# A change to a kernel

A Trainium2 kernel in raw Bass. Each change is traced through the code before it is run; then its result is given, and at the end why.

## The inputs

From the reference program:

~~~python
D_MODEL = 1024
BATCH = 1
SEQ = 512
DEPTH = 2
MIX_WIDTH = 2 * D_MODEL
RET_WIDTH = MIX_WIDTH // 4
SSD_WIDTH = MIX_WIDTH // 2
FOX_WIDTH = MIX_WIDTH // 4
RET_HEAD_DIM = 128
RET_HEADS = RET_WIDTH // RET_HEAD_DIM
SSD_HEAD_DIM = 64
SSD_HEADS = SSD_WIDTH // SSD_HEAD_DIM
SSD_GROUPS = 2
SSD_STATE = 128
CONV_K = 4
CONV_DIM = SSD_WIDTH + 2 * SSD_GROUPS * SSD_STATE
FOX_HEAD_DIM = 64
FOX_HEADS = FOX_WIDTH // FOX_HEAD_DIM
CHUNK = 128
Q_BLOCK = 128
ROPE_BASE = 10000.0
EPS = 1e-6
IN_SIZES = (RET_WIDTH, RET_WIDTH, RET_WIDTH, RET_WIDTH,
            CONV_DIM, SSD_HEADS, SSD_WIDTH,
            FOX_WIDTH, FOX_WIDTH, FOX_WIDTH, FOX_WIDTH,
            FOX_HEADS)
N_IN = sum(IN_SIZES)
IN_OFFSETS = tuple(int(v) for v in np.cumsum(IN_SIZES)[:-1])
D_MIX = D_MODEL
D_FF = 2816
NSA_HEADS = 8
NSA_KV_GROUPS = 2
NSA_HEAD_DIM = 64
NSA_GROUP_SIZE = NSA_HEADS // NSA_KV_GROUPS
NSA_OUT = NSA_HEADS * NSA_HEAD_DIM
NSA_KV_DIM = NSA_KV_GROUPS * NSA_HEAD_DIM
def setup_inputs(seed=0):
    out = dict(first_inputs(seed))
    for name, value in second_inputs(seed + 1).items():
        if name != "x":
            out[name + "_2"] = value
    return out
def setup_inputs(seed=0):
    import zlib
    import numpy as np
    out = dict(_drawn_inputs(seed))
    spreads = {}
    factors = {'norm_g': 5.457,
     'conv_b': 6.82,
     'd_skip': 114.6,
     'ssd_norm_g': 8.0,
     'b_forget': 3.563,
     'final_g': 2.686,
     'cmp_pe_2': 5.096,
     'gla_wa2_2': 3.189,
     'gla_ba_2': 8.0,
     'gla_norm_g_2': 7.535}
    for name, (base, spread) in spreads.items():
        noise = np.random.default_rng([zlib.crc32(name.encode()), seed]).standard_normal(out[name].shape)
        drawn = base * np.exp(spread * noise) if base else spread * noise
        out[name] = __import__('jax').numpy.asarray(drawn.astype(out[name].dtype))
    for name, factor in factors.items():
        out[name] = (out[name] * factor).astype(out[name].dtype)
    return out
~~~

## The kernel

This version passes the check below. Parts that the changes do not touch are left out, as marked.

~~~python
from contextlib import ExitStack
import numpy as np
import concourse.bass as bass
from concourse import mybir
from concourse.alu_op_type import AluOpType as ALU
F32 = mybir.dt.float32
F32R = mybir.dt.float32r
I32 = mybir.dt.int32
ACT = mybir.ActivationFunctionType
AX = mybir.AxisListType
P = 128
T = 512
NT = T // P
D = 1024
KD = D // P
DEPTH = 2
UC = 256
UNIT = KD * UC
SLOTS = 2
# ... lines 20 to 26 left out
FH, FD = 8, 64
# ... lines 28 to 30 left out
NH, NG, HD = 8, 2, 64
# ... lines 32 to 50 left out
def split3(ap, a):
    return ap.rearrange("p (a b) -> p a b", a=a)
# ... lines 53 to 56 left out
class Stream:
    def __init__(self, loaded, high, low):
        self.loaded, self.high, self.low = loaded, high, low
        self.units, self.freed = [], []
        self.sent = self.rounded = self.lowered = 0
    def add(self, source, n, sem, value):
        self.units.append((source, n))
        self.freed.append((sem, value))
        return len(self.units) - 1
    def send(self, sp, raw, upto):
        while self.sent < min(upto, len(self.units)):
            u = self.sent
            source, n = self.units[u]
            if u >= SLOTS:
                sp.wait_ge(self.low, u - SLOTS + 1)
            sp.dma_start(raw[:, u % SLOTS, 0:n], source).then_inc(self.loaded[u % SLOTS], 16)
            self.sent += 1
    def round(self, eng, op, raw, parts, upto):
        while self.rounded < min(upto, len(self.units)):
            u = self.rounded
            n = self.units[u][1]
            eng.wait_ge(self.loaded[u % SLOTS], 16 * (u // SLOTS + 1))
            if u >= SLOTS:
                eng.wait_ge(*self.freed[u - SLOTS])
            op(parts[:, u % SLOTS, 0, 0:n], raw[:, u % SLOTS, 0:n]).then_inc(self.high, 1)
            self.rounded += 1
    def lower(self, pool, raw, parts, upto):
        while self.lowered < min(upto, len(self.units)):
            u = self.lowered
            n = self.units[u][1]
            pool.wait_ge(self.high, u + 1)
            pool.tensor_tensor(parts[:, u % SLOTS, 1, 0:n], raw[:, u % SLOTS, 0:n],
                               parts[:, u % SLOTS, 0, 0:n].bitcast(F32), ALU.subtract).then_inc(self.low, 1)
            self.lowered += 1
def build(nc, dr, out):
    ctx = ExitStack()
    with ctx:
# ... lines 94 to 97 left out
        def sem(name):
            s = holder[0].enter_context(nc.semaphore(name))
            scope.append(s)
            return s
# ... lines 102 to 110 left out
        PS = ctx.enter_context(nc.psum_tensor("PS", [P, 8, 512], F32))
        x_all = sb("x_all", KD * T)
        xs_all = sb("x_parts", 2 * KD * T, F32R)
        w_raw = sb("w_raw", SLOTS * UNIT)
        w_parts = sb("w_parts", 2 * SLOTS * UNIT, F32R)
# ... lines 116 to 120 left out
        RAW = split3(w_raw[:, :], SLOTS)
        WP = w_parts[:, :].rearrange("p (s a n) -> p s a n", s=SLOTS, a=2)
# ... lines 123 to 133 left out
        class Arena:
            def __init__(self, name, n):
                phase[0].close()
                phase[0] = ExitStack()
                self.n, self.at = n, 0
                self.t = sb(f"{name}_buffers", n, stack=phase[0])
# ... lines 140 to 156 left out
            holder[0].close()
            holder[0] = ctx
            scope.clear()
        def chain(eng, s):
            n = [0]
            def link(ins):
                n[0] += 1
                ins.then_inc(s, 1)
                eng.wait_ge(s, n[0])
            return link
        begin_phase()
        s_in, s_x = sem("inputs_loaded"), sem("x_loaded")
        s_vc = sem("setup_vector_step")
        s_red = sem("angles_reduced")
        s_sin = sem("sines_ready")
        COS, SIN = spec[:, C1N:C1N + T], spec[:, C1N + T:C1N + 2 * T]
        first = ExitStack()
        m_all = sb("m_all", 16 * T, stack=first)
        mod = sb("mod", 40, stack=first)
        silu_c = mod[:, 32:40]
        F8 = sb("F8", T, stack=first)
        small = sb("small", 516, stack=first)
        M = split3(m_all[:, :], 16)
# ... lines 180 to 209 stand in the diff
            ang, k, r, r2, g = (ar.take(T) for _ in range(5))
            @block.sync
            def _(sp):
                sp.dma_start(cst[:, :], dr["c0"]).then_inc(s_in, 16)
                sp.dma_start(posi, dr["pos"]).then_inc(s_in, 16)
                sp.dma_start(silu_c, dr["c"]).then_inc(s_in, 16)
                sp.dma_start(spec[:, 0:C1N], dr["c1"]).then_inc(s_in, 16)
                ss.load(sp, range(0, NEARLY, 2))
                sp.dma_start(x_all[:, :], dr["x"]).then_inc(s_x, 16)
                sp.wait_ge(s_x, 16)
            @block.tensor
            def _(pe):
                pe.wait_ge(s_sin, 1)
                for u in range(NEARLY):
                    ss.tensor(pe, u)
            @block.vector
            def _(dve):
                link = chain(dve, s_vc)
                dve.wait_ge(s_in, 64)
                link(dve.tensor_copy(ang, posi))
                link(dve.tensor_scalar(ang, ang, const("freq"), None, ALU.mult))
                link(dve.tensor_scalar(k, ang, float(1 / (2 * np.pi)), 12582912.0, ALU.mult, ALU.add))
                link(dve.tensor_scalar(k, k, 12582912.0, None, ALU.subtract))
# ... lines 233 to 245 left out
                ss.vector(dve)
            @block.scalar
            def _(act):
                ss.load(act, (1, 3))
# ... lines 250 to 254 left out
                ss.load(act, (5, 7))
        end_phase()
        def of_layer(name, l, *ix):
            t = dr[name][bass.ds(l, 1)]
# ... lines 259 to 261 left out
        def column_sum(pe, bank, tiles, ready, base=0):
            for n, t in enumerate(tiles):
                pe.wait_ge(ready, base + n + 1)
                last = pe.matmul(PS[:, bank, :], ones, t, start=(n == 0), stop=(n == len(tiles) - 1))
            return last
        class Project:
            def __init__(self, stream, projected, evacuated):
                self.stream, self.projected, self.evacuated = stream, projected, evacuated
                self.jobs = []
            def feature_major(self, source, ncols, tiles, ktiles=KD):
                u = self.stream.add(source, ktiles * ncols, self.projected, len(self.jobs) + len(tiles))
# ... lines 273 to 276 left out
            def token_major(self, source, ncols):
                u = self.stream.add(source, KD * ncols, self.projected, len(self.jobs) + NT)
# ... lines 279 to 282 left out
            def run(self, pe, j, part, ready=None):
# ... lines 284 to 287 left out
                w = [WP[:, u % SLOTS, a, 0:kt * ncols].rearrange("p (k n) -> p k n", k=kt) for a in range(2)]
                for k in range(kt):
                    if ready is not None:
                        pe.wait_ge(ready, k + 1)
                    for n, (a, b) in enumerate(((0, 0), (0, 1), (1, 0))):
                        start, stop = k == 0 and n == 0, k == kt - 1 and n == 2
                        if kind == "f":
                            last = pe.matmul(PS[0:m, j % 2, :], w[a][:, k, c:c + m], part(b, k),
                                             start=start, stop=stop)
                        else:
                            last = pe.matmul(PS[:, j % 2, 0:m], part(a, k)[:, c * P:(c + 1) * P], w[b][:, k, :],
                                             start=start, stop=stop)
                last.then_inc(self.projected, 1)
            def after(self, j, act):
                u = self.jobs[j][0] if j >= 0 else -1
                if j + 1 == len(self.jobs) or self.jobs[j + 1][0] != u:
                    self.stream.round(act, act.copy, RAW, WP, u + 1 + SLOTS)
        tokens = lambda a, k: XS[:, a, k, :]
        class Attention:
            def __init__(self, name, heads, q, kf, vf, rows, buf):
                self.heads, self.q, self.kf, self.vf, self.rows = heads, q, kf, vf, rows
                self.steps = NT * heads
                (self.scored, self.smax, self.prob, self.turned, self.copied, self.weighted,
                 self.taken) = (sem(f"{name}_{x}") for x in (
# ... lines 312 to 326 stand in the diff
                for t in range(i + 1):
                    last = pe.transpose(PS[:, 6 + s % 2, t * P:(t + 1) * P],
# ... lines 329 to 343 stand in the diff
                    self.turn(pe, s)
                    if s + 2 < self.steps:
# ... lines 346 to 355 stand in the diff
                    act.activation(self.p[:, s % 2, 0:n], self.sm[:, s % 2, 0:n], ACT.Exp,
                                   bias=self.nm[:, s:s + 1], scale=-1.0,
# ... lines 358 to 364 stand in the diff
                    dve.tensor_tensor_reduce(self.sm[:, s % 2, 0:n], PS[:, 4 + s % 2, 0:n],
# ... lines 366 to 372 stand in the diff
                    dve.tensor_copy(self.pt[:, s % 2, 0:n], PS[:, 6 + s % 2, 0:n]).then_inc(self.copied, 1)
                maximum(0)
                for s in range(self.steps):
                    if s + 1 < self.steps:
# ... lines 377 to 384 stand in the diff
            projected, evacuated = sem("projected"), sem("evacuated")
            proj = Project(stream, projected, evacuated)
            drl = lambda name, *ix: of_layer(name, l, *ix)
            ada_of = lambda u: dr["w_ada"][bass.ds(l * 12 + u, 1)].rearrange("a p n -> (a p) n")
            two = [(0, P), (P, P)]
            wu = lambda i: drl("w_in", i)
            J = {}
            J["rq"] = [proj.feature_major(wu(i), UC, two) for i in (0, 1)][0]
            J["rk"] = [proj.feature_major(wu(i), UC, two) for i in (2, 3)][0]
            J["rg"] = [proj.feature_major(wu(i), UC, two) for i in (4, 5)][0]
            J["rv"] = [proj.token_major(wu(i), UC) for i in (6, 7)][0]
            end_r = len(stream.units)
            J["dtf"] = proj.feature_major(drl("w_dtf"), P, [(0, P)])
            J["bc"] = [proj.feature_major(wu(i), UC, two) for i in (8, 9)][0]
            J["xs"] = [proj.feature_major(wu(i), UC, two) for i in range(10, 14)][0]
            J["z"] = [proj.token_major(wu(i), UC) for i in range(14, 18)][0]
            end_s = len(stream.units)
            J["fq"] = [proj.feature_major(wu(i), UC, two) for i in (18, 19)][0]
            J["fk"] = [proj.feature_major(wu(i), UC, two) for i in (20, 21)][0]
            J["fv"] = [proj.token_major(wu(i), UC) for i in (22, 23)][0]
            J["fg"] = [proj.token_major(wu(i), UC) for i in (24, 25)][0]
            end_f = len(stream.units)
            J["out"] = [proj.feature_major(drl("w_out", i), P, [(0, P)], ktiles=16) for i in range(8)][0]
# ... lines 408 to 421 left out
            with nc.Block() as block:
# ... lines 423 to 425 left out
                def _(sp):
                    sp.dma_start(par[:, 0:P1N], drl("par1")).then_inc(s_par, 16)
                    stream.send(sp, RAW, SLOTS)
                @block.gpsimd
                def _(pool):
                    stream.lower(pool, RAW, WP, SLOTS)
# ... lines 432 to 435 left out
                def _(act):
# ... lines 437 to 440 left out
                    stream.round(act, act.copy, RAW, WP, SLOTS)
                @block.vector
                def _(dve):
                    link = chain(dve, s_dv)
                    dve.wait_ge(s_par, 16)
                    link(dve.tensor_tensor(msb[:, 0:16], raw_mod, p1("b_ada")[:, 0:16], ALU.add))
                    link(dve.scalar_tensor_tensor(amul, msb[:, 8:16], 1.0, p1("norm_g"), ALU.add, ALU.mult))
                    dve.wait_ge(s_rms, 1)
                    link(dve.reciprocal(rstd[:, :], rms))
# ... lines 450 to 468 left out
            with nc.Block() as block:
# ... lines 470 to 478 left out
                gate = split3(m_all[:, 4 * T:12 * T], 2)
                H = lambda k: M[:, (12 + k) % 16, :]
                jq, jg, jv = J["rq"], J["rg"], J["rv"]
                nj = J["dtf"]
                @block.sync
                def _(sp):
                    for n in range(2):
                        sp.dma_start(gate[:, n, 0:UNIT], ada_of(NEARLY + n)).then_inc(s_gl[n], 16)
                    stream.send(sp, RAW, 4)
                    for n in range(2, NADA - NEARLY):
                        sp.wait_ge(s_gu, n - 1)
                        sp.dma_start(gate[:, n % 2, 0:UNIT], ada_of(NEARLY + n)).then_inc(s_gl[n % 2], 16)
                        stream.send(sp, RAW, 4 + n - 1)
                    stream.send(sp, RAW, end_r + 2 * SLOTS)
                @block.gpsimd
                def _(pool):
                    stream.lower(pool, RAW, WP, end_r + SLOTS)
                @block.tensor
                def _(pe):
                    for j in range(nj):
                        proj.run(pe, j, tokens, s_hl if j == 0 else None)
                        if j in (5, 7, 11, 15):
                            n = (5, 7, 11, 15).index(j)
                            pe.wait_ge(s_gl[n % 2], 16 * (n // 2 + 1))
                            modulation(pe, NEARLY + n, split3(gate[:, n % 2, 0:UNIT], KD)).then_inc(s_gu, 1)
# ... lines 504 to 548 left out
                def _(act):
# ... lines 550 to 556 left out
                    for j in range(nj):
# ... lines 558 to 569 left out
                        else:
                            u, t = divmod(j - jv, NT)
# ... lines 572 to 582 left out
                def _(dve):
# ... lines 584 to 602 left out
                    dve.wait_ge(s_gu, NADA - NEARLY)
# ... lines 604 to 649 left out
            with nc.Block() as block:
# ... lines 651 to 661 left out
                zu = [split3(t, NT) for t in (m_all[:, 8 * T:10 * T], m_all[:, 10 * T:12 * T],
# ... lines 663 to 665 left out
                seg = split3(m_all[:, 12 * T:16 * T], 2)
# ... lines 667 to 673 left out
                Ft = F8[0:FH, :]
# ... lines 675 to 678 left out
                def _(sp):
                    sp.dma_start(sel[0:SH, :], dr["sel"]).then_inc(s_sel, 16)
                    stream.send(sp, RAW, end_s + 2 * SLOTS)
                @block.gpsimd
                def _(pool):
                    pool.memset(pre[:, :, 0:3], 0.0).then_inc(s_pad, 1)
                    stream.lower(pool, RAW, WP, end_s + SLOTS)
                @block.tensor
                def _(pe):
# ... lines 688 to 704 left out
                    for c in range(NT):
                        for b in range(c + 1):
                            last = pe.matmul(PS[0:FH, 6, c * P:(c + 1) * P], lg[:, b, 16:24],
# ... lines 708 to 792 left out
                def _(act):
                    def evacuate(j):
# ... lines 795 to 806 left out
                        else:
                            u, t = divmod(j - jz, NT)
# ... lines 809 to 832 left out
                    act.copy(Ft, PS[0:FH, 6, :]).then_inc(s_smt, 1)
# ... lines 834 to 879 left out
                def _(dve):
# ... lines 881 to 889 left out
                    link(dve.reciprocal(w1, w1))
# ... lines 891 to 922 left out
                    for n in range(4, 12):
                        convolve(n)
                        if n < 8:
                            h = n - 4
                            link(dve.reciprocal(M[:, 12 + h, :], M[:, 12 + h, :]))
# ... lines 928 to 970 left out
                    for s in range(8):
                        c, g = steps[s]
                        if g == 0:
                            scale_x(c)
                            if c < NT - 1:
                                state_input(c)
                        weigh(s)
                        combine(s)
                    dve.wait_ge(evacuated, je)
                    for c in range(NT):
                        for u in range(4):
                            yu = xt[:, c, u * UC:(u + 1) * UC]
                            last = dve.tensor_tensor(yu, yu, zu[u][:, c, :], ALU.mult)
                        last.then_inc(s_yz, 1)
                    dve.wait_ge(s_yz, NT)
                    dve.wait_ge(s_r2, 1)
                    link(dve.reciprocal(rst, rst))
                    for c in range(NT):
                        dve.tensor_scalar(xt[:, c, :], xt[:, c, :], rst[:, c:c + 1], None, ALU.mult).then_inc(s_yn, 1)
            s_aug = sem("fox_bias_rows_loaded")
            s_fb = sem("fox_bias_rows_ready")
            s_fv = sem("fox_vector_step")
# ... lines 993 to 998 stand in the diff
                v, fg = split3(ar.take(4 * T), 4), split3(ar.take(4 * T), 4)
                rinv = ar.take(FH)
                buf = (split3(ar.take(2 * T), 2), split3(ar.take(2 * T), 2), split3(ar.take(2 * T), 2),
                       ar.take(32), ar.take(32))
                att = Attention("fox", FH, q, lambda h: k[:, h, :],
                                lambda h, t: v[:, t, h * FD:(h + 1) * FD], 104, buf)
                jq, jk, jv, jg, je = J["fq"], J["fk"], J["fv"], J["fg"], J["out"]
                @block.sync
# ... lines 1007 to 1013 stand in the diff
                @block.tensor
# ... lines 1015 to 1026 stand in the diff
                            last = pe.transpose(PS[:, 2 + f % 2, i * P:(i + 1) * P], fg[:, i, f * P:(f + 1) * P], ident)
                        last.then_inc(s_ft, 1)
                @block.scalar
                def _(act):
                    for j in range(jq, je):
                        proj.after(j - 1, act)
                        act.wait_ge(projected, j + 1)
                        b = PS[:, j % 2, :]
                        if j < jv:
                            dst, h = (q, j - jq) if j < jk else (k, j - jk)
                            act.copy(dst[0:64, 2 * h, :], b[0:64, :])
                            act.copy(dst[0:64, 2 * h + 1, :], b[64:128, :]).then_inc(evacuated, 1)
                        elif j < jg:
                            u, t = divmod(j - jv, NT)
                            act.copy(v[:, t, u * UC:(u + 1) * UC], b[:, 0:UC]).then_inc(evacuated, 1)
                        else:
                            u, t = divmod(j - jg, NT)
                            act.activation(fg[:, t, u * UC:(u + 1) * UC], b[:, 0:UC], ACT.Silu).then_inc(evacuated, 1)
                    proj.after(je - 1, act)
# ... lines 1046 to 1051 stand in the diff
                    link = chain(dve, s_fv)
                    dve.wait_ge(s_aug, 32)
# ... lines 1054 to 1081 stand in the diff
                @block.tensor
                def _(pe):
# ... lines 1084 to 1092 stand in the diff
                        act.copy(xs16[:, k, :], M[:, k, :]).then_inc(s_mh, 1)
                    for m in range(KD):
                        proj.after(J["out"] + m, act)
                @block.vector
                def _(dve):
                    for k in range(16):
                        dve.wait_ge(s_mh, k + 1)
                        dve.tensor_tensor(low16[:, k, :], M[:, k, :], xs16[:, k, :].bitcast(F32),
                                          ALU.subtract).then_inc(s_ml, 1)
                    for m in range(KD):
                        j = J["out"] + m
# ... lines 1104 to 1110 stand in the diff
        rstd_all = sb("rstd", T)
        class Ahead:
            def __init__(self, name, source):
                self.source = source
                self.loaded, self.high, self.low = (sem(f"{name}_{x}") for x in ("loaded", "rounded", "split"))
            def sync(self, sp):
                sp.dma_start(RAW[:, 0, :], self.source).then_inc(self.loaded, 16)
            def scalar(self, act):
                act.wait_ge(self.loaded, 16)
                act.copy(WP[:, 0, 0, :], RAW[:, 0, :]).then_inc(self.high, 1)
            def gpsimd(self, pool):
                pool.wait_ge(self.high, 1)
                pool.tensor_tensor(WP[:, 0, 1, :], RAW[:, 0, :], WP[:, 0, 0, :].bitcast(F32),
                                   ALU.subtract).then_inc(self.low, 1)
        begin_phase()
        s_g, s_sq, s_ss, s_rms, s_rc, s_xn, s_xh, s_xl = (sem(f"final_{x}") for x in (
            "gain_loaded", "squared", "square_sum", "rms", "reciprocal", "normed", "rounded", "split"))
        ahead = Ahead("first_ffn_unit", dr["w_gu"][0])
        ar = Arena("between", KD * T + T + KD)
        with nc.Block() as block:
            sq = split3(ar.take(KD * T), KD)
            rms = ar.take(T)
            gain = ar.take(KD)
            @block.sync
            def _(sp):
                sp.dma_start(gain, dr["final_g"]).then_inc(s_g, 16)
                sp.dma_start(spec[:, 0:C2N], dr["c2"]).then_inc(s_g, 16)
# ... lines 1138 to 1155 left out
            def _(dve):
                dve.wait_ge(s_rms, 1)
                dve.reciprocal(rms, rms).then_inc(s_rc, 1)
# ... lines 1159 to 1169 left out
        class LayerNorm:
            def __init__(self, name, sq, acc, ready, base, gain, bias):
                self.sq, self.acc, self.rstd, self.ready, self.base = sq, acc, rstd_all[:, :], ready, base
                self.gain, self.bias = gain, bias
                (self.tiles, self.sum, self.centred, self.squared, self.added, self.std, self.inv, self.scaled,
                 self.done, self.high, self.low) = (sem(f"{name}_{x}") for x in (
                     "tiles_added", "sum", "centred", "squared", "square_added", "deviation", "inverse", "scaled", "normed",
                     "rounded", "split"))
            def tensor(self, pe):
                column_sum(pe, 6, [self.acc], self.tiles, KD).then_inc(self.sum, 1)
                for k in range(KD):
                    pe.wait_ge(self.squared, k + 1)
                    pe.matmul(PS[:, 7, :], ones, self.sq[:, k % 2, :], start=(k == 0),
                              stop=(k == KD - 1)).then_inc(self.added, 1)
# ... lines 1184 to 1204 left out
            def vector(self, dve):
                dve.wait_ge(self.sum, 1)
                for k in range(KD):
                    dve.scalar_tensor_tensor(X[:, k, :], PS[:, 6, :], -1.0 / D, X[:, k, :],
                                             ALU.mult, ALU.add).then_inc(self.centred, 1)
                dve.wait_ge(self.std, 1)
                dve.reciprocal(self.rstd, self.rstd).then_inc(self.inv, 1)
                dve.wait_ge(self.inv, 1)
                dve.wait_ge(self.squared, KD)
# ... lines 1214 to 1222 left out
        def feed_forward(l, half, s_par, after, before=None):
# ... lines 1224 to 1237 left out
            gu = lambda u: dr["w_gu"][bass.ds(l * (2 * KF) + (u + half * KF), 1)].rearrange("a p n -> (a p) n")
            dn = dr["w_d"][bass.ds(l, 1)]
            flat = lambda t: t.rearrange("p a t -> p (a t)")
            with nc.Block() as block:
                @block.sync
                def _(sp):
                    if half == 0:
                        sp.dma_start(par[:, 0:P2N], dr["par2"][bass.ds(l, 1)].rearrange("a p n -> (a p) n")).then_inc(s_par, 16)
                    sp.sem_inc(s_lo, 3)
                    sp.sem_inc(s_ld[0], 16)
                    sp.dma_start(RAW[:, 1, :], gu(1)).then_inc(s_ld[1], 16)
                    with sp.Fori(1, KH) as i:
                        for b in range(2):
                            sp.wait_ge(s_lo, i * 2 + (b + 1))
                            sp.dma_start(RAW[:, b, :], gu(i * 2 + b)).then_inc(s_ld[b], 16)
                    with sp.Fori(0, KD) as m:
                        for b in range(2):
                            sp.wait_ge(s_lo, m * 2 + (KF + b + 1))
                            sp.dma_start(RAW[:, b, 0:DN], dn[:, half, bass.ds(m, 1), :, b * DN:(b + 1) * DN]
# ... lines 1257 to 1260 left out
                def _(pool):
                    def lower(b, n, count):
                        pool.wait_ge(s_hi, count)
                        pool.tensor_tensor(WP[:, b, 1, 0:n], RAW[:, b, 0:n], WP[:, b, 0, 0:n].bitcast(F32),
# ... lines 1265 to 1327 left out
                def _(dve):
                    def high(b, n, count, used):
                        dve.wait_ge(s_ld[b], count)
                        dve.wait_ge(s_u, used)
                        dve.tensor_copy(WP[:, b, 0, 0:n], RAW[:, b, 0:n]).then_inc(s_hi, 1)
# ... lines 1333 to 1374 left out
        def mixer_streams(l):
            stream = Stream([sem(f"mix_weights_loaded_{i}") for i in range(SLOTS)], sem("mix_weights_rounded"),
# ... lines 1377 to 1382 left out
            J = {}
# ... lines 1384 to 1387 left out
            end_c = len(stream.units)
            J["u"] = proj.feature_major(wu(4), UC, two)
            J["gr"] = proj.feature_major(wu(6), UC, two)
            end_1 = len(stream.units)
# ... lines 1392 to 1395 left out
            end_2 = len(stream.units)
            J["out"] = [proj.feature_major(drl("w_out2", i), UC, two) for i in range(4)][0]
            return stream, projected, evacuated, proj, J, end_c, end_1, end_2
        class MixerAhead:
            def __init__(self, stream):
                self.stream = stream
            def sync(self, sp):
                self.stream.send(sp, RAW, SLOTS)
            def scalar(self, act):
                self.stream.round(act, act.copy, RAW, WP, SLOTS)
            def gpsimd(self, pool):
                self.stream.lower(pool, RAW, WP, SLOTS)
        def mix_tokens(l, streams, after, before):
# ... lines 1409 to 1465 left out
            with nc.Block() as block:
# ... lines 1467 to 1470 left out
                def _(sp):
                    sp.dma_start(w1[0:64].rearrange("p v l e -> p (v l e)"), drl("w_c1")).then_inc(s_mw, 16)
                    sp.dma_start(sw, drl("w_small")).then_inc(s_mw, 16)
                    stream.send(sp, RAW, end_c + 2 * SLOTS)
                @block.gpsimd
                def _(pool):
                    pool.memset(vbd, 0.0).then_inc(s_zc, 1)
                    pool.memset(kc_[0:64], 0.0).then_inc(s_zc, 1)
                    stream.lower(pool, RAW, WP, end_c + SLOTS)
                @block.tensor
                def _(pe):
# ... lines 1482 to 1485 left out
                    for v in range(2):
                        for l_ in range(CB):
                            a, r = divmod(l_, CS)
# ... lines 1489 to 1535 left out
            with nc.Block() as block:
# ... lines 1537 to 1545 left out
                ss = ar.take(32)
# ... lines 1547 to 1550 left out
                def _(sp):
                    stream.send(sp, RAW, end_1 + 2 * SLOTS)
                @block.gpsimd
                def _(pool):
# ... lines 1555 to 1560 left out
                    stream.lower(pool, RAW, WP, end_1)
# ... lines 1562 to 1577 left out
                    stream.lower(pool, RAW, WP, end_1 + SLOTS)
# ... lines 1579 to 1633 left out
                def _(act):
# ... lines 1635 to 1667 left out
                    act.activation(ss[0:64, :], ss[0:64, :], ACT.Sqrt, bias=EPS, scale=1.0 / GV).then_inc(s_r, 1)
                @block.vector
                def _(dve):
# ... lines 1671 to 1678 left out
                    link(dve.reciprocal(one, one))
# ... lines 1680 to 1718 left out
                    dve.tensor_reduce(ss[0:64, :], osq.rearrange("p c (h v) -> p (c h) v", h=GH), AX.X,
                                      ALU.add).then_inc(s_s2, 1)
                    dve.wait_ge(s_r, 1)
                    link(dve.reciprocal(ss[0:64, :], ss[0:64, :]))
                    o3 = oa.rearrange("p c (h v) -> p (c h) v", h=GH)
                    dve.tensor_tensor(o3, o3, spread(ss[0:64, :], GV), ALU.mult).then_inc(s_n, 1)
# ... lines 1725 to 1728 left out
            s_cs, s_cd, s_ce, s_cn, s_cv, s_ct, s_ctc, s_co, s_cf = (sem("cmpatt_" + x) for x in (
                "scored", "shifted", "exp", "normed", "vector_step", "turned", "turned_copied", "weighted", "added"))
# ... lines 1731 to 1733 left out
            with nc.Block() as block:
                q = split3(ar.take(NH * T), NH)
# ... lines 1736 to 1743 left out
                mx, den, coef = ar.take(8), ar.take(8), ar.take(8)
                tmp = ar.take(T)
                glT = tmp[0:24, :]
                att = [Attention(n, NH, q, (lambda w: lambda h: kk[:, w, h // 4, :])(w),
                                 (lambda w: lambda h, t: v[:, t, w * P + (h // 4) * HD:w * P + (h // 4 + 1) * HD])(w),
                                 64, buf) for w, n in enumerate(("selected", "window"))]
                jl, jq, jk, jv, je = J["gl"], J["nq"], J["k"], J["v"], J["out"]
                @block.sync
                def _(sp):
                    stream.send(sp, RAW, end_2 + 2 * SLOTS)
                @block.gpsimd
                def _(pool):
                    stream.lower(pool, RAW, WP, end_2 + SLOTS)
                @block.tensor
                def _(pe):
                    for j in range(jl, jk):
                        proj.run(pe, j, tokens)
                        if j == jq:
                            pe.wait_ge(evacuated, jq)
# ... lines 1763 to 1767 left out
                    for i in range(NT):
                        if i >= 2:
                            pe.wait_ge(s_cd, i - 1)
                        for h in range(NH):
# ... lines 1772 to 1797 left out
                    for a in att:
# ... lines 1799 to 1809 left out
                def _(act):
                    def evacuate_heads(j):
# ... lines 1812 to 1814 left out
                        if j < jq:
                            ins = act.activation(glT, bk[0:24, :], ACT.Sigmoid)
                        elif j < jv:
                            d = (lambda h: q[0:64, 2 * (j - jq) + h, :]) if j < jk else (lambda h: kk[0:64, j - jk, h, :])
# ... lines 1819 to 1835 left out
                    for a in att:
# ... lines 1837 to 1841 left out
                def _(dve):
# ... lines 1843 to 1846 left out
                    add = split3(const("cmpadd", C2, spec), 4)
                    keep = split3(const("cmpmul", C2, spec), 4)
                    for i in range(NT):
                        dve.wait_ge(s_cs, i + 1)
                        p3 = split3(pc[:, i, :], NH)
                        link(dve.tensor_tensor(p3, split3(PS[:, 4 + i % 2, 0:256], NH), repeat(add[:, i, :], NH), ALU.add))
                        link(dve.tensor_reduce(mx, p3, AX.X, ALU.max))
                        dve.tensor_tensor(p3, p3, spread(mx, 32), ALU.subtract).then_inc(s_cd, 1)
                        dve.wait_ge(s_cd, i + 1)
                    for i in range(NT):
                        dve.wait_ge(s_ce, i + 1)
                        p3 = split3(pc[:, i, :], NH)
                        link(dve.tensor_tensor(p3, p3, repeat(keep[:, i, :], NH), ALU.mult))
                        link(dve.tensor_reduce(den, p3, AX.X, ALU.add))
                        link(dve.tensor_scalar(den, den, 1e-30, None, ALU.max))
                        link(dve.reciprocal(den, den))
                        dve.tensor_tensor(p3, p3, spread(den, 32), ALU.mult).then_inc(s_cn, 1)
                        dve.wait_ge(s_cn, i + 1)
                    for i in range(NT):
                        dve.wait_ge(s_co, i + 1)
                        dve.wait_ge(s_gc, 1)
                        dve.tensor_tensor(split3(otok[:, i, :], NH), split3(PS[:, 2 + i % 2, :], NH),
# ... lines 1869 to 1882 stand in the diff
                    for w in range(2):
                        att[w].vector(dve, finish_of(w))
                    dve.sem_inc(s_os, 1)
            s_mh, s_ml = sem("mix_rounded"), sem("mix_split")
            ar = Arena("mix_output", 3 * T)
            with nc.Block() as block:
                sq, acc = split3(ar.take(2 * T), 2), ar.take(T)
                ln = LayerNorm("mix_norm", sq, acc, evacuated, J["out"], p2("ln_g")[:, 8:16], p2("ln_b")[:, 8:16])
                @block.sync
                def _(sp):
                    stream.send(sp, RAW, len(stream.units))
                    sp.wait_ge(stream.low, len(stream.units))
                    after.sync(sp)
                @block.gpsimd
                def _(pool):
                    stream.lower(pool, RAW, WP, len(stream.units))
                    after.gpsimd(pool)
                @block.tensor
                def _(pe):
                    for j in range(J["out"], J["out"] + KD):
                        proj.run(pe, j, tokens, s_ml if j == J["out"] else None)
                    ln.tensor(pe)
                @block.scalar
# ... lines 1906 to 1914 left out
                def _(dve):
                    for k in range(KD):
                        dve.wait_ge(s_mh, k + 1)
                        dve.tensor_tensor(XS[:, 1, k, :], M[:, k, :], XS[:, 0, k, :].bitcast(F32),
                                          ALU.subtract).then_inc(s_ml, 1)
# ... lines 1920 to 1931 left out
        def second_layer(l):
            s_par = sem("parameters2_loaded")
            first_of = lambda u: dr["w_gu"][bass.ds(l * (2 * KF) + u, 1)].rearrange("a p n -> (a p) n")
# ... lines 1935 to 1946 left out
def constants():
# ... lines 1948 to 1966 left out
    for n, w in enumerate((2, 4, 8, 16)):
        a, r = divmod(n, 2)
# ... lines 1969 to 1977 left out
    aug_q, aug_k = np.zeros((40, FH, T), f), np.zeros((40, FH, T), f)
    for h in range(FH):
# ... lines 1980 to 1982 left out
def layout(a):
    def units(w, cols, n):
        L, K, _ = w.shape
        w = w[:, :, cols].reshape(L, K // P, P, len(cols) // n, n)
        return np.ascontiguousarray(w.transpose(0, 3, 2, 1, 4)).reshape(L, len(cols) // n, P, -1)
    def padded(w, cols):
        w = np.concatenate([w[:, :, cols], np.zeros((DEPTH, D, P - len(cols)), np.float32)], axis=2)
        return units(w, np.arange(P), P)[:, 0]
# ... lines 1991 to 1999 left out
    ada = units(a["w_ada"], r(0, 3072), UC).reshape(DEPTH * 12, P, UNIT)
    d = dict(w_ada=np.concatenate([ada, np.zeros((8, P, UNIT), np.float32)]), w_in=units(a["w_in"], cols, UC),
             w_dtf=padded(a["w_in"], np.concatenate([r(dt, 16), r(fr, 8)])),
             w_out=units(a["w_out"], r(0, D), P))
# ... lines 2004 to 2016 left out
    d["w_in2"] = units(w, cols, UC)
    d["w_ga"] = padded(w, r(ga, 16))
    d["w_gl"] = padded(w, r(gl, 24))
    d["w_out2"] = units(a["w_out_2"], r(0, D), UC)
    wg, wu = (a[n].reshape(2 * DEPTH, D, FF) for n in ("ffn_wg_2", "ffn_wu_2"))
    gu = np.stack([units(wg, r(0, FF), P), units(wu, r(0, FF), P)], axis=3)
    d["w_gu"] = np.concatenate([gu.reshape(2 * DEPTH * KF, P, 2 * D), np.zeros((1, P, 2 * D), np.float32)])
    d["w_d"] = units(a["ffn_wd_2"].reshape(2 * DEPTH, FF, D), r(0, D), P).reshape(DEPTH, 2, KD, P, FF)
# ... lines 2025 to 2028 left out
    for n in range(4):
        t, q = divmod(n, 2)
# ... lines 2031 to 2037 left out
def kernel(**inputs):
# ... lines 2039 to 2043 left out
    dr = {k: nc.dram_tensor(f"in_{k}", v.shape, mybir.dt.from_np(v.dtype), kind="ExternalInput").ap()
          for k, v in arrays.items()}
    out = nc.dram_tensor("out", (P, KD * T), F32, kind="ExternalOutput").ap()
    build(nc, dr, out)
# ... lines 2048 to 2050 left out
~~~

## The check

Each version is built for the chip and then run in the instruction-level simulator with its race detector on. The run must end, and the outputs must be finite and agree with the reference within bounds. A version can fail by a data race, a semaphore race, a deadlock, NaN or inf, wrong values, a read of memory that it has not written, or a refusal by the build. The simulator fills memory that was never written with NaN and refuses most reads of bytes that still belong to an earlier tile.

## Change 1, to the kernel above

~~~diff
--- before.py
+++ after.py
@@ -180,30 +180,32 @@
         raw_mod = small[:, 500:516]
         NADA, NEARLY = 12, 8
         ada = split3(m_all[:, :], 4)
-        def modulation(pe, u, w):
+        def modulation(pe, u, w, bank=7):
             for j in range(2):
                 c = 2 * u + j
                 for k in range(KD):
-                    last = pe.matmul(PS[:, 7, c:c + 1], w[:, k, j * P:(j + 1) * P],
+                    last = pe.matmul(PS[:, bank, c:c + 1], w[:, k, j * P:(j + 1) * P],
                                      silu_c[:, k:k + 1], start=(k == 0), stop=(k == KD - 1))
             return last
         class ShiftAndScale:
-            def __init__(self, name, source):
-                self.source = source
-                self.loaded = [sem(f"{name}_loaded_{i}") for i in range(4)]
+            def __init__(self, name, source, ring, bank):
+                self.source, self.ring, self.bank = source, ring, bank
+                self.loaded = [sem(f"{name}_loaded_{i}") for i in range(len(ring))]
                 self.used, self.taken = sem(f"{name}_used"), sem(f"{name}_taken")
             def load(self, eng, units):
+                n = len(self.ring)
                 for u in units:
-                    if u >= 4:
-                        eng.wait_ge(self.used, u - 3)
-                    eng.dma_start(ada[:, u % 4, :], self.source(u)).then_inc(self.loaded[u % 4], 16)
+                    if u >= n:
+                        eng.wait_ge(self.used, u - n + 1)
+                    eng.dma_start(self.ring[u % n], self.source(u)).then_inc(self.loaded[u % n], 16)
             def tensor(self, pe, u):
-                pe.wait_ge(self.loaded[u % 4], 16 * (u // 4 + 1))
-                modulation(pe, u, split3(ada[:, u % 4, :], KD)).then_inc(self.used, 1)
+                n = len(self.ring)
+                pe.wait_ge(self.loaded[u % n], 16 * (u // n + 1))
+                modulation(pe, u, split3(self.ring[u % n], KD), self.bank).then_inc(self.used, 1)
             def vector(self, dve):
                 dve.wait_ge(self.used, NEARLY)
-                dve.tensor_copy(raw_mod, PS[:, 7, 0:16]).then_inc(self.taken, 1)
-        ss = ShiftAndScale("first_ada", lambda u: dr["w_ada"][u])
+                dve.tensor_copy(raw_mod, PS[:, self.bank, 0:16]).then_inc(self.taken, 1)
+        ss = ShiftAndScale("first_ada", lambda u: dr["w_ada"][u], [ada[:, i, :] for i in range(4)], 7)
         ar = Arena("setup", 6 * T)
         with nc.Block() as block:
             posi = ar.take(T).bitcast(I32)
@@ -312,15 +314,18 @@
                      "scored", "max_taken", "probabilities", "turned", "turned_copied", "weighted",
                      "output_taken"))
                 self.sm, self.p, self.pt, self.nm, self.rs = buf
+            def place(self, s):
+                o, h = divmod(s, self.heads)
+                return o, NT - 1 - o, h
             def score(self, pe, s):
-                i, h = divmod(s, self.heads)
+                _, i, h = self.place(s)
                 n = (i + 1) * P
                 if s >= 2:
                     pe.wait_ge(self.smax, s - 1)
                 pe.matmul(PS[:, 4 + s % 2, 0:n], self.q[0:self.rows, h, i * P:(i + 1) * P],
                           self.kf(h)[0:self.rows, 0:n], start=True, stop=True).then_inc(self.scored, 1)
             def turn(self, pe, s):
-                i = s // self.heads
+                _, i, _ = self.place(s)
                 pe.wait_ge(self.prob, s + 1)
                 if s >= 2:
                     pe.wait_ge(self.copied, s - 1)
@@ -329,15 +334,15 @@
                                         self.p[:, s % 2, t * P:(t + 1) * P], ident)
                 last.then_inc(self.turned, 1)
             def weigh(self, pe, s):
-                i, h = divmod(s, self.heads)
+                o, i, h = self.place(s)
                 pe.wait_ge(self.copied, s + 1)
-                if h == 0 and i >= 2:
-                    pe.wait_ge(self.taken, i - 1)
+                if h == 0 and o >= 2:
+                    pe.wait_ge(self.taken, o - 1)
                 for t in range(i + 1):
                     last = pe.matmul(PS[:, i % 2, h * FD:(h + 1) * FD], self.pt[:, s % 2, t * P:(t + 1) * P],
                                      self.vf(h, t), start=(t == 0), stop=(t == i))
                 last.then_inc(self.weighted, 1)
-            def tensor(self, pe):
+            def tensor(self, pe, extra=None, ss=None):
                 self.score(pe, 0)
                 self.score(pe, 1)
                 for s in range(self.steps):
@@ -346,10 +351,12 @@
                         self.score(pe, s + 2)
                     if s >= 1:
                         self.weigh(pe, s - 1)
+                    if extra and s in extra:
+                        ss.tensor(pe, extra[s])
                 self.weigh(pe, self.steps - 1)
             def scalar(self, act):
                 for s in range(self.steps):
-                    n = (s // self.heads + 1) * P
+                    n = (NT - s // self.heads) * P
                     act.wait_ge(self.smax, s + 1)
                     if s >= 2:
                         act.wait_ge(self.turned, s - 1)
@@ -358,7 +365,7 @@
                                    accum_out=self.rs[:, s:s + 1]).then_inc(self.prob, 1)
             def vector(self, dve, finish):
                 def maximum(s):
-                    n = (s // self.heads + 1) * P
+                    n = (NT - s // self.heads) * P
                     dve.wait_ge(self.scored, s + 1)
                     if s >= 2:
                         dve.wait_ge(self.prob, s - 1)
@@ -366,7 +373,7 @@
                                              const("causal")[:, T - n:T], -(FD ** -0.5), 3.0e38,
                                              ALU.add, ALU.min, self.nm[:, s:s + 1]).then_inc(self.smax, 1)
                 def copy(s):
-                    n = (s // self.heads + 1) * P
+                    n = (NT - s // self.heads) * P
                     dve.wait_ge(self.turned, s + 1)
                     if s >= 2:
                         dve.wait_ge(self.weighted, s - 1)
@@ -377,8 +384,8 @@
                         maximum(s + 1)
                     copy(s)
                     if s % self.heads == 1 and s > self.heads:
-                        finish(s // self.heads - 1)
-                finish(NT - 1)
+                        finish(s // self.heads - 1, NT - s // self.heads)
+                finish(NT - 1, 0)
         def first_layer(l):
             stream = Stream([sem(f"weights_loaded_{i}") for i in range(SLOTS)], sem("weights_rounded"),
                             sem("weights_lowered"))
@@ -993,6 +1000,7 @@
             s_fx = sem("fox_tile_ready")
             s_ft = sem("fox_output_turned")
             s_fe = sem("fox_output_copied")
+            ss = ShiftAndScale("ada", lambda u: ada_of(NADA + u), [m_all[:, 12 * T:16 * T]], 3)
             ar = Arena("fox", 15500)
             with nc.Block() as block:
                 q, k = split3(ar.take(FH * T), FH), split3(ar.take(FH * T), FH)
@@ -1007,7 +1015,11 @@
                 def _(sp):
                     sp.dma_start(q[64:104, :, :], dr["aug_q"].rearrange("p (h t) -> p h t", h=FH)).then_inc(s_aug, 16)
                     sp.dma_start(k[64:104, :, :], dr["aug_k"].rearrange("p (h t) -> p h t", h=FH)).then_inc(s_aug, 16)
+                    for n in range(4):
+                        ss.load(sp, (n,))
+                        stream.send(sp, RAW, end_s + 2 * SLOTS + 2 * n + 2)
                     stream.send(sp, RAW, end_f + 2 * SLOTS)
+                    ss.load(sp, range(4, NEARLY))
                 @block.gpsimd
                 def _(pool):
                     stream.lower(pool, RAW, WP, end_f + SLOTS)
@@ -1015,12 +1027,15 @@
                 def _(pe):
                     for j in range(jq, je):
                         proj.run(pe, j, tokens)
+                        if j in (jq + 3, jq + 7, jq + 15, jq + 19):
+                            ss.tensor(pe, (jq + 3, jq + 7, jq + 15, jq + 19).index(j))
                     pe.wait_ge(evacuated, je)
                     pe.wait_ge(s_fb, 2)
-                    att.tensor(pe)
+                    att.tensor(pe, {4: 4, 11: 5, 18: 6, 26: 7}, ss)
                     for f in range(NT):
                         if f == 0:
                             pe.wait_ge(s_fx, NT)
+                            pe.wait_ge(ss.taken, 1)
                         if f >= 2:
                             pe.wait_ge(s_fe, f - 1)
                         for i in range(NT):
@@ -1046,6 +1061,8 @@
                     att.scalar(act)
                     for f in range(NT):
                         act.wait_ge(s_ft, f + 1)
+                        if f == 0:
+                            act.wait_ge(ss.used, NEARLY)
                         act.copy(M[:, 12 + f, :], PS[:, 2 + f % 2, :]).then_inc(s_fe, 1)
                 @block.vector
                 def _(dve):
@@ -1054,28 +1071,25 @@
                     dve.tensor_scalar(q[96:104, :, :], repeat(F8[0:FH, :], FH), FD ** 0.5, None,
                                       ALU.mult).then_inc(s_fb, 1)
                     dve.tensor_copy(k[64:72, :, :], repeat(F8[0:FH, :], FH)).then_inc(s_fb, 1)
-                    def finish(i):
-                        dve.wait_ge(att.weighted, FH * (i + 1))
-                        dve.wait_ge(att.prob, FH * (i + 1))
-                        link(dve.reciprocal(rinv, att.rs[:, FH * i:FH * (i + 1)]))
+                    def finish(o, i):
+                        dve.wait_ge(att.weighted, FH * (o + 1))
+                        dve.wait_ge(att.prob, FH * (o + 1))
+                        link(dve.reciprocal(rinv, att.rs[:, FH * o:FH * (o + 1)]))
                         g = split3(fg[:, i, :], FH)
                         link(dve.tensor_tensor(g, g, spread(rinv, FD), ALU.mult))
                         dve.tensor_tensor(g, g, split3(PS[:, i % 2, :], FH), ALU.mult).then_inc(att.taken, 1)
-                        dve.wait_ge(att.taken, i + 1)
+                        dve.wait_ge(att.taken, o + 1)
                     att.vector(dve, finish)
+                    ss.vector(dve)
                     dve.sem_inc(s_fx, NT)
             s_mh, s_ml = sem("mixed_rounded"), sem("mixed_split")
-            ss = ShiftAndScale("ada", lambda u: ada_of(NADA + u))
             ar = Arena("output", 1)
             xs16 = xs_all[:, :].rearrange("p (k t) -> p k t", k=16)
             low16 = ar.parts("mixed_low", 16 * T).rearrange("p (k t) -> p k t", k=16)
             with nc.Block() as block:
                 @block.sync
                 def _(sp):
-                    sp.wait_ge(s_ml, 16)
-                    for m in range(4):
-                        ss.load(sp, (2 * m, 2 * m + 1))
-                        stream.send(sp, RAW, end_f + 2 * SLOTS + m + 1)
+                    stream.send(sp, RAW, len(stream.units))
                 @block.gpsimd
                 def _(pool):
                     stream.lower(pool, RAW, WP, len(stream.units))
@@ -1084,9 +1098,6 @@
                     for j in range(J["out"], J["out"] + KD):
                         proj.run(pe, j, lambda a, k: (low16 if a else xs16)[:, k, :],
                                  s_ml if j == J["out"] else None)
-                        if j > J["out"]:
-                            ss.tensor(pe, j - J["out"] - 1)
-                    ss.tensor(pe, NEARLY - 1)
                 @block.scalar
                 def _(act):
                     for k in range(16):
@@ -1104,7 +1115,6 @@
                         dve.wait_ge(projected, j + 1)
                         dve.scalar_tensor_tensor(X[:, m, :], PS[:, j % 2, :], mod[:, 16 + m:17 + m], X[:, m, :],
                                                  ALU.mult, ALU.add).then_inc(evacuated, 1)
-                    ss.vector(dve)
         layers(first_layer)
         phase[0].close()
         first.close()
@@ -1869,14 +1879,14 @@
                                           spread(gates[:, i, :, 0], HD), ALU.mult).then_inc(s_cf, 1)
                     def finish_of(w):
                         a = att[w]
-                        def finish(i):
-                            dve.wait_ge(a.weighted, NH * (i + 1))
-                            dve.wait_ge(a.prob, NH * (i + 1))
-                            link(dve.reciprocal(coef, a.rs[:, NH * i:NH * (i + 1)]))
+                        def finish(o, i):
+                            dve.wait_ge(a.weighted, NH * (o + 1))
+                            dve.wait_ge(a.prob, NH * (o + 1))
+                            link(dve.reciprocal(coef, a.rs[:, NH * o:NH * (o + 1)]))
                             link(dve.tensor_tensor(coef, coef, gates[:, i, :, w + 1], ALU.mult))
                             dve.tensor_tensor(split3(tmp, NH), split3(PS[:, i % 2, :], NH), spread(coef, HD),
                                               ALU.mult).then_inc(a.taken, 1)
-                            dve.wait_ge(a.taken, i + 1)
+                            dve.wait_ge(a.taken, o + 1)
                             link(dve.tensor_tensor(otok[:, i, :], otok[:, i, :], tmp, ALU.add))
                         return finish
                     dve.wait_ge(s_cf, NT)
~~~

### Trace

1. The diff, in order.
- `modulation` gains `bank=7`. `ShiftAndScale` gains `ring` and `bank`; the setup instance keeps four 2048-column slots of `m_all` and bank 7.
- `Attention` gets `place(s)`: query tiles run i = 3,2,1,0 with ordinal o = 0..3. `score`, `turn`, `weigh`, the three `n` formulas and the `finish(o, i)` calls follow. `tensor` takes `extra` and `ss`.
- The fox phase creates `ss` with one slot `m_all[:, 12 * T:16 * T]` and bank 3. Its loads go on sync, its matmuls between projections and attention steps, its copy after `att.vector`.
- New waits: PE on `ss.taken` and ACT on `ss.used`, both at f == 0.
- The output block loses its ada loads, the `s_ml` wait, the modulation and the copy.
- Both `finish` functions use o for semaphores and `rs`, and i for data.

2. Setup instance. With n = 4, `u - n + 1` is u-3, as before, and the loaded target is 16*(u//4+1), as before. The gate units NEARLY+n call `modulation` with the default bank 7. Unchanged behaviour.

3. Shapes of the new ring. UNIT = 8*256 = 2048 fp32 and 4*T = 2048, so one unit fills tiles 12 to 15 exactly. `split3(..., KD)` gives [128, 8, 256], and j selects 128 of 256 columns. Units 0..7 fill columns 0..15 of bank 3, every column that `raw_mod` copies. At l = 1 `ada_of(12+7)` is row 31; `w_ada` has 24 + 8 rows. In bounds.

4. Does the ring overwrite live data? In the preceding block tiles 12 to 15 are `seg`; that block has ended. In the fox block q, k, v, fg and the buffers come from the arena, and the printed use of tiles 12 to 15 is `act.copy(M[:, 12 + f, :], ...)`. ACT waits `ss.used` >= 8 before the first copy. `used` 8 comes from unit 7's last matmul, which followed the wait for `loaded` 128, so both the DMA write and the PE read precede it. Reuse inside the ring: load u waits `used` >= u, and matmuls complete in program order by the Trainium skill's TensorE page. Each wait 16*(u+1) on the single `loaded` semaphore also has only one DMA in flight, so partial increments from two transfers cannot mix.

5. Can sync and PE deadlock? Eight units belong to fox, numbered from e = end_s: fq e, e+1 (two jobs each), fk e+2, e+3, fv e+4, e+5 (four each), fg e+6, e+7. So je = jq+24. The earlier block sent through e+3 and lowered through e+1.
- n=0: load 0 goes out at once. Sending e+4, e+5 needs `low` >= e+4, hence e+3 lowered, hence e+1 used by job jq+3. PE reaches jq+3 with e+1 already lowered, and unit 0's matmul then finds its data.
- n=1: load 1 waits `used` 1, raised after jq+3. Jobs jq+4..7 use e+2, e+3, already sent. PE then waits for load 1, which depends only on earlier events. Sending e+6, e+7 needs e+5 lowered, freed by job jq+7, whose `projected` increment precedes the modulation wait.
- n=2: load 2 needs `used` 2 from that point. PE consumes it after jq+15. Sending e+8, e+9 needs e+7 lowered, which needs e+5 freed at jq+15.
- n=3: load 3 needs `used` 3, after jq+15, and PE consumes it after jq+19. The following send to e+12 needs e+9 lowered, freed by jq+23; load 3 precedes that send, so PE is not held by it.

6. Tail of the loads. `ss.load(sp, range(4, 8))` waits `used` 4..7. ACT's `proj.after(je - 1, act)` rounds through e+9 before attention, and the pool lowers to end_f+SLOTS = e+10, so the sends finish. Attention consumes units 4..7 at s = 4, 11, 18, 26, in order, all below 32. Load 5 needs unit 4 consumed at s=4, before PE asks for unit 5 at s=11. No cycle.

7. Is bank 3 free? Projection uses 0/1, scores 4/5, turns 6/7, weighing 0/1. The final transposes use 2 + f%2, so f=1 writes bank 3. PE waits `ss.taken` >= 1 at f=0, after DVE has read bank 3. DVE reaches `ss.vector` after `att.vector`, and `used` 8 was raised by PE at s=26, so neither side waits on the other's later work. Each column's eight matmuls form a closed group, and no other group in bank 3 is open, so the Trainium skill's zero region on the PSUM page does no harm.

8. Reversed tiles, slots and banks. s=0: o=0, i=3, n=512, bank 1. s=8: i=2, n=384, bank 0. s=16: o=2, i=1, bank 1 again; `weigh` waits `taken` >= 1, from finish(0,3). s=24: i=0, bank 0, waits `taken` 2. s=31: n=128. The `n` in ACT and DVE, (4 - s//8)*P, equals (i+1)*P throughout, and the causal slice `T - n` depends on n alone.

9. `finish` calls. s=9 gives (0,3), s=17 (1,2), s=25 (2,1), the end (3,0). `rs` is written at column s, so FH*o is right; `fg`, `gates`, `otok` and bank take i. At s=9 DVE waits `weighted` 8; `weigh(7)` stands in PE's s=8 iteration, before `turn(9)`, which DVE already needed. No hang.

10. Does the first step read data too early, now that it spans all 512 keys and values? In fox PE waits `evacuated` je and `s_fb` 2 first. In the second attention pair the PE lines before `a.tensor` are left out. What is printed is that `weigh` and `score` carry no per-tile input wait.

11. Handing over from selected to window attention. The first bank is now 1, just finished as i... correction: the selected pass ends on i=0, bank 0, and the window pass opens on bank 1. Its `weigh(0)` needs `copied` 1, issued by DVE after the selected pass's last `finish`, which waits `taken` 4. Both banks are therefore drained. `sm`, `p` and `pt` are likewise past `weighted` 32 and `prob` 32. Score bank 4 was read by maximum(30), before the `copied` 32 that PE awaited.

12. Output block. The removed `sp.wait_ge(s_ml, 16)` protected `m_all` from ada loads that no longer exist there; weights go to RAW, whose reuse `send` guards with `low`. PE has no remaining consumer of `ss`. `raw_mod` is written at the end of fox and read in the next layer's first block; its previous reader was earlier on DVE in an ended block.

13. Weighing. No printed line leaves a fault. The riskiest new access is the ada DMA into tiles 12 to 15, closed by `act.wait_ge(ss.used, NEARLY)`; next is bank 3, closed by `pe.wait_ge(ss.taken, 1)`. Residual doubt lies in unprinted uses of those tiles and the unprinted PE wait of step 10. The forecast is that the version passes.

Verdict before the run: it passes the check (chance of passing: 88 in 100).

### Result

The version passed the check.

## Why change 1 passed

A near version deadlocked:

~~~text
DeadlockException: Deadlock detected!
simulate(): machine quiescent with 50 timeline(s) still parked — deadlock:
  core 0 I-10777: parked on SemWait { wait: SyncWait { sync_type: semaphore, id: 114, ant_name: Some("weights_lowered"), wait_mode: sem_ge_imm, wait_value: Some(27), wait_reg: None }, receive_overhead_ns: 0 }
  core 0 I-3398: parked on SemWait { wait: SyncWait { sync_type: semaphore, id: 113, ant_name: Some("weights_rounded"), wait_mode: sem_ge_imm, wait_value: Some(27), wait_reg: None }, receive_overhead_ns: 35 }
[cut]
~~~

From that version to this one:

~~~diff
--- before.py
+++ after.py
@@ -1028,6 +1028,6 @@
                     for j in range(jq, je):
                         proj.run(pe, j, tokens)
-                        if j in (jq + 3, jq + 6, jq + 9, jq + 13):
-                            ss.tensor(pe, (jq + 3, jq + 6, jq + 9, jq + 13).index(j))
+                        if j in (jq + 3, jq + 7, jq + 15, jq + 19):
+                            ss.tensor(pe, (jq + 3, jq + 7, jq + 15, jq + 19).index(j))
                     pe.wait_ge(evacuated, je)
                     pe.wait_ge(s_fb, 2)
~~~

The place most likely to break was the one-slot ring, whose modulation loads share one in-order sync queue with the weight sends. Counting units gives end_s = 19 and end_f = 27.

In the loop, n=2 sends up to 19 + 4 + 4 + 2 = 29, so units 27 and 28 go out before load 3. Unit 28 waits `weights_lowered` >= 27, meaning unit 26 lowered. Rounding unit 26 waits for unit 24 to be freed, which happens at the end of job jq+15. Load 3 therefore cannot be issued until jq+15 is done, and PE must not ask for it earlier.

`if j in (jq + 3, jq + 7, jq + 15, jq + 19):` asks at jq+19. The near version asked at jq+13. There PE waits for load 3, sync is parked on `weights_lowered` >= 27 and the pool on `weights_rounded` >= 27: the two values printed. The ACT and PE waits are cut from the message, so those two links come from the code. The rule also comes from the code: a PE wait must not need a load queued behind a send that needs later PE jobs.

On a chip. No chip run of this version is shown, and a pass in the simulator leaves that open.

The trace in hindsight. The forecast was right. Step 5 decided it: it found that the n=2 send needs e+7 lowered, which needs e+5 freed at jq+15, and that load 3 is asked for only after jq+19. Recounted with e = 19, its targets hold: e+9 is unit 28, and its wait is `low` >= 27. Step 10 rested on left-out PE lines before `a.tensor`; the pass settles that doubt and the one about unprinted uses of tiles 12 to 15, for the simulator only. Step 13 named the DMA into tiles 12 to 15 and bank 3 as riskiest, while the near run shows that the order of loads and sends was at least as tight; step 5 had closed it.

To carry over. When loads for a second consumer are interleaved with a weight stream on one in-order queue, work out for each load which job the sends queued ahead of it need, and check that the consumer waits for that load only after that job.
